# A change to a kernel

A Trainium2 kernel in raw Bass. Each change is traced through the code before it is run; then its result is given, and at the end why.

## The inputs

From the reference program:

~~~python
D_MODEL = 1024
BATCH = 1
SEQ = 1024
DEPTH = 2
N_MIXERS = 2
N_HEADS = 8
HEAD_DIM = 64
V_DIM = 2 * HEAD_DIM
Q_BLOCK = 128
ROPE_THETA = 10000.0
CONV_WIDTH = 3
D_FF = 2816
RMS_EPS = 1e-5
N_ATTN_LAYERS = (DEPTH + N_MIXERS - 1) // N_MIXERS
N_CONV_LAYERS = (DEPTH + N_MIXERS - 2) // N_MIXERS
kernel_name = 'hybrid_diffattn_shortconv_encoder'
_drawn_inputs = setup_inputs
def setup_inputs(seed: int = 0) -> dict:
    key = jax.random.key(seed)
    ks = jax.random.split(key, 24)
    def nrm(k, shape, scale):
        return jax.random.normal(k, shape, dtype=jnp.float32) * scale
    NA, NC, L = N_ATTN_LAYERS, N_CONV_LAYERS, DEPTH
    x = nrm(ks[0], (BATCH, SEQ, D_MODEL), 1.0)
    positions = jnp.broadcast_to(jnp.arange(SEQ, dtype=jnp.int32), (BATCH, SEQ))
    return {
        'x': x,
        'positions': positions,
        'attn_norm_g': 1.0 + nrm(ks[1], (NA, D_MODEL), 0.02),
        'attn_w_qkv': nrm(ks[2], (NA, D_MODEL, 3 * D_MODEL), D_MODEL ** -0.5),
        'attn_lambda_q1': nrm(ks[3], (NA, HEAD_DIM), 0.1),
        'attn_lambda_k1': nrm(ks[4], (NA, HEAD_DIM), 0.1),
        'attn_lambda_q2': nrm(ks[5], (NA, HEAD_DIM), 0.1),
        'attn_lambda_k2': nrm(ks[6], (NA, HEAD_DIM), 0.1),
        'attn_subln_g': 1.0 + nrm(ks[7], (NA, V_DIM), 0.02),
        'attn_w_o': nrm(ks[8], (NA, D_MODEL, D_MODEL), D_MODEL ** -0.5),
        'conv_norm_g': 1.0 + nrm(ks[9], (NC, D_MODEL), 0.02),
        'conv_w_in': nrm(ks[10], (NC, D_MODEL, 3 * D_MODEL), D_MODEL ** -0.5),
        'conv_w': nrm(ks[11], (NC, CONV_WIDTH, D_MODEL), CONV_WIDTH ** -0.5),
        'conv_w_out': nrm(ks[12], (NC, D_MODEL, D_MODEL), D_MODEL ** -0.5),
        'ffn_norm_g': 1.0 + nrm(ks[13], (L, D_MODEL), 0.02),
        'ffn_w_up': nrm(ks[14], (L, D_MODEL, 2 * D_FF), D_MODEL ** -0.5),
        'ffn_conv_w': nrm(ks[15], (L, CONV_WIDTH, 2 * D_FF), CONV_WIDTH ** -0.5),
        'ffn_conv_b': nrm(ks[16], (L, 2 * D_FF), 0.02),
        'ffn_w_down': nrm(ks[17], (L, D_FF, D_MODEL), D_FF ** -0.5),
        'final_norm_g': 1.0 + nrm(ks[18], (D_MODEL,), 0.02),
    }
def setup_inputs(seed=0):
    import zlib
    import numpy as np
    out = dict(_drawn_inputs(seed))
    spreads = {}
    factors = {'attn_lambda_q2': 35.789,
     'attn_subln_g': 2.86,
     'conv_norm_g': 2.721,
     'ffn_norm_g': 2.842,
     'ffn_conv_b': 2.929,
     'final_norm_g': 8.422}
    for name, (base, spread) in spreads.items():
        noise = np.random.default_rng([zlib.crc32(name.encode()), seed]).standard_normal(out[name].shape)
        drawn = base * np.exp(spread * noise) if base else spread * noise
        out[name] = __import__('jax').numpy.asarray(drawn.astype(out[name].dtype))
    for name, factor in factors.items():
        out[name] = (out[name] * factor).astype(out[name].dtype)
    return out
~~~

## The kernel

This version passes the check below. Parts that the changes do not touch are left out, as marked.

~~~python
from contextlib import ExitStack
import numpy as np
import concourse.bass as bass
from concourse import mybir
F32 = mybir.dt.float32
F32R = mybir.dt.float32r
I32 = mybir.dt.int32
ALU = mybir.AluOpType
ACT = mybir.ActivationFunctionType
AX_X = mybir.AxisListType.X
P = 128
D = 1024
S = 1024
KT = D // P
HALF = 512
DFF = 2816
FT = DFF // P
HEADS = 8
HD = 64
VD = 2 * HD
QT = S // P
# ... lines 22 to 44 left out
KP = KT // 2
# ... lines 46 to 52 left out
def wait(eng, sem, value):
    if isinstance(value, int) and value <= 0:
        return
    eng.wait_ge(sem, value)
def build(nc, x_in, positions, weights, ups, params_in, consts_in, lams_in, out):
    ctx = ExitStack()
    with ctx:
        def sb(name, shape, dt=F32, stack=ctx):
            return stack.enter_context(nc.sbuf_tensor(name, shape, dt))
        def sem(name):
            return ctx.enter_context(nc.semaphore(name))
        q_dram = [nc.dram_tensor(f"q{w}_scratch", (HEADS, P, S), F32, kind="Internal").ap() for w in ("h", "l")]
        k_dram = [nc.dram_tensor(f"k{w}_scratch", (HEADS, P, S), F32, kind="Internal").ap() for w in ("h", "l")]
        v_dram = [nc.dram_tensor(f"v{w}_scratch", (HEADS, P, S), F32, kind="Internal").ap() for w in ("h", "l")]
# ... lines 67 to 77 left out
        K = 1024
        XR = (nc.sbuf_base + 63) // 64 * 64
        AR = XR + 32 * K
        ER = AR + 168 * K
        def at(name, shape, where, dt=F32):
            return nc.alloc_sbuf_tensor_at(name, shape, dt, offset=where)
        X = at("X", [P, KT, S], XR)
        XGh = at("XGh", [P, KT, S], AR, F32R)
        XGl = at("XGl", [P, KT, S], AR + 32 * K, F32R)
        cu = at("cu", [P, S + 2], AR + 64 * K)
        R = at("R", [P, S], AR + 80 * K)
        Yh = at("Yh", [P, KT, S], AR + 84 * K, F32R)
        Yl = at("Yl", [P, KT, S], AR + 116 * K, F32R)
        Xr = at("Xr", [P, 4, S], XR + 16 * K, F32R)
        sq = at("sq", [P, 2, S], AR + 152 * K)
        acc = at("acc", [P, S], AR + 160 * K)
        Wst = [at(f"Wst{t}", [P, 2, 1024], ER + 8 * K * t, F32R) for t in range(2)]
        pos_land = at("pos_land", [P, S], AR + 72 * K, I32)
        W_more = at("W_more", [P, 2, 1024], AR + 40 * K, F32R)
        Wraw_more = at("Wraw_more", [P, 1024], AR + 44 * K)
        Wraw = [at(f"Wraw{t}", [P, 1024], ER + 8 * K * t + 4 * K) for t in range(2)]
        XB = [at(f"XB{t}", [P, 2, 7, HALF], AR + 28 * K * t, F32R) for t in range(KP)]
        XBf = [at(f"XBf{t}", [P, 2, 7, HALF], AR + 28 * K * t) for t in range(KP)]
        U1 = [at(f"U1_{t}", [P, 2, 4, HALF], AR + w * K, F32R) for t, w in enumerate((152, 112))]
        U1f = [at(f"U1f_{t}", [P, 2, 4, HALF], AR + w * K) for t, w in enumerate((152, 112))]
        U2 = [at(f"U2_{t}", [P, 2, 3, HALF], AR + w * K, F32R) for t, w in enumerate((140, 128))]
        U2f = [at(f"U2f_{t}", [P, 2, 3, HALF], AR + w * K) for t, w in enumerate((140, 128))]
        rawg = at("rawg", [P, S + 2], XR + 4 * K)
        rawv = at("rawv", [P, S + 2], XR + 4 * K + 4160)
        sP1, sP5, sU2 = (at(f"sP{t}", [P, HALF], XR + 4 * K + 8320 + 2 * K * t) for t in range(3))
        Tg = at("Tg", [P, S], XR + 10 * K + 8320)
        Tv = at("Tv", [P, S], XR + 14 * K + 8320)
        FR = at("FR", [P, S], XR + 28 * K)
        S4f = at("S4f", [P, HALF], ER + 16 * K)
        U2h_first = at("U2h_first", [P, 3, HALF], ER, F32R)
        U2l_first = at("U2l_first", [P, HALF], ER + 6 * K, F32R)
        h_rest = [0, 8, 16, 24, 92] + [36 + 8 * t for t in range(7)] + [92 + 8 * t for t in range(7)]
        h_at = [[144, 152, 160] + h_rest, [116, 124, 132] + h_rest]
        Hs = [[at(f"H{l}_{t}", [P, 2, S], AR + w * K, F32R) for t, w in enumerate(h_at[l])] for l in range(2)]
        Hf = [[at(f"Hf{l}_{t}", [P, S], AR + w * K + 4 * K) for t, w in enumerate(h_at[l])] for l in range(2)]
        y_at = [(140, 144), (148, 152), (156, 160), (164, 84), (88, 92), (96, 100), (104, 108), (128, 132)]
        y_last = (3, 4, 5, 6, 0, 1, 2, 7)
        Ys = [[at(f"Y{t}_{w}", [P, S], AR + where * K, F32R) for w, where in enumerate(y_at[t])] for t in range(KT)]
        Yf = [at(f"Yf{t}", [P, S], AR + y_at[t][1] * K) for t in range(KT)]
# ... lines 122 to 124 left out
        q_hl, k_hl, v_hl = ([Yh[:, t, :], Yl[:, t, :]] for t in range(3))
        P0 = [X[:, 0, :], X[:, 1, :]]
        P1_last = at("P1_last", [P, S], AR + 148 * K)
# ... lines 128 to 134 left out
        KK, QQ, VV = head_tiles(XGh, Xr, Yh, Yl)
        def is_first(h):
            return isinstance(h, int) and h == 0
        def is_last(h):
            return isinstance(h, int) and h == HEADS - 1
# ... lines 140 to 146 stand in the diff
        ot = osb
        dg = at("dg", [P, HALF], ER + 16 * K)[:, :]
# ... lines 149 to 155 stand in the diff
        def gcol(norm, kt):
            return par[:, C_NORM + norm * KT + kt:C_NORM + norm * KT + kt + 1]
        w_in = [sem("w_in0"), sem("w_in1")]
        w_hi, w_lo, tile_done = sem("w_hi"), sem("w_lo"), sem("tile_done")
        y_head = sem("y_head_read")
        x_in_sem = [sem(f"x_in{k}") for k in range(KT)]
        x_again = [sem(f"x_again{k}") for k in range(2)]
        x_st = [sem(f"x_stored{k}") for k in range(KT)]
        h_in = [sem(f"h_in{k}") for k in range(8)]
        par_in = sem("par_in")
        small_in, ones_set, pos_in = sem("small_in"), sem("ones_set"), sem("pos_in")
        lam_ch = sem("lam_ch")
        stored = sem("stored")
        N = [dict(x=sem(f"n{n}_x_final"), hi=sem(f"n{n}_hi"), lo=sem(f"n{n}_lo"), sq=sem(f"n{n}_sq"),
                  used=sem(f"n{n}_sq_used")) for n in range(5)]
        sum_done, sum_read, r_made, first_s3 = sem("norm_sum"), sem("norm_sum_read"), sem("norm_r"), sem("first_s3")
        G = [dict(cp=sem(f"g{l}_copied"), t=sem(f"g{l}_t_made")) for l in range(3)]
        final_out, last_half = sem("final_out"), sem("last_half")
        v_out, rot_read, rot_sum = sem("v_out"), sem("rot_read"), sem("rot_sum")
        vt_done, q_out, k_out = sem("vt_done"), sem("q_out"), sem("k_out")
        q_st, k_st, v_st = sem("q_stored"), sem("k_stored"), sem("v_stored")
        tab, sin_done = sem("rotary_tables"), sem("sin_done")
        lam_sum, lam_exp, lam_done = sem("lam_sum"), sem("lam_exp"), sem("lam_done")
        k_in, q_in, v_in = sem("k_landed"), sem("q_landed"), sem("v_landed")
        kh_made, kl_made, qh_made, ql_made = sem("kh_made"), sem("kl_made"), sem("qh_made"), sem("ql_made")
# ... lines 181 to 187 stand in the diff
        yh_made, yl_made = sem("yh_made"), sem("yl_made")
        cu_made, ct_mid, ct_made = sem("cu_made"), sem("ct_mid"), sem("ct_made")
        cy_made, cy_st, cyh, cyl = sem("cy_made"), [sem(f"cy_stored{t}") for t in range(2)], sem("cyh_made"), sem("cyl_made")
        y_in = [sem(f"y_in{t}") for t in range(KT - 2)]
        F = {k: sem(f"ffn_{k}") for k in ("a0", "a1", "b0", "b1", "sums", "hi", "lo", "mm", "out", "ev", "rn", "mid",
# ... lines 193 to 196 left out
        def load_tile(eng, n, s, cols=1024):
            wait(eng, tile_done, n - 1)
            eng.dma_start(Wraw[s][:, 0:cols], weights[bass.ds(n, 1), :, 0:cols].rearrange("a p n -> p (a n)")
                          ).then_inc(w_in[s], 16)
        def split_hi(act, n_half, s, cols=1024, more=False):
            act.wait_ge(w_in[s], 16 * (n_half + 1))
            w, raw = (W_more, Wraw_more) if more else (Wst[s], Wraw[s])
            act.activation(w[:, 0, 0:cols], raw[:, 0:cols], ACT.Copy).then_inc(w_hi, 1)
        def split_lo(pool, n, s, cols=1024, more=False):
            pool.wait_ge(w_hi, n + 1)
            w, raw = (W_more, Wraw_more) if more else (Wst[s], Wraw[s])
            pool.tensor_tensor(w[:, 1, 0:cols], raw[:, 0:cols], w[:, 0, 0:cols].bitcast(F32), ALU.subtract
# ... lines 209 to 215 left out
        def products(pe, ps, wh, wl, mh, ml, first, last):
            for w, m, begin in ((wh, mh, first), (wh, ml, False), (wl, mh, False)):
                for h in range(2):
                    ins = pe.matmul(ps[:, h * HALF:(h + 1) * HALF], w, m[:, h * HALF:(h + 1) * HALF],
                                    start=begin, stop=last and w is wl)
            return ins
        def full_job(pe, n, s, ps_slot, mh, ml, ready=None, head=False, more=False):
            pe.wait_ge(w_lo, n + 1)
            w = W_more if more else Wst[s]
            for kt in range(KT):
                if ready is not None:
                    pe.wait_ge(ready[0], kt + 1)
                    pe.wait_ge(ready[1], kt + 1)
                c = slice(kt * P, (kt + 1) * P)
                ins = products(pe, slot(ps_slot), w[:, 0, c], w[:, 1, c], mh[:, kt, :], ml[:, kt, :],
                               kt == 0, kt == KT - 1)
                if head and kt == KT - 3:
                    ins.then_inc(y_head, 1)
            ins.then_inc(tile_done, 1)
        def square_sum(pe, n):
            src = X[:, 0, :] if 0 < n < 4 else acc[:, :]
            pe.wait_ge(N[n]["used"], KT - 1)
            for h in range(2):
                ins = pe.matmul(slot(3)[:, h * HALF:(h + 1) * HALF], ones[:, :], src[:, h * HALF:(h + 1) * HALF],
                                start=True, stop=True)
            ins.then_inc(sum_done, 1)
# ... lines 242 to 246 left out
        def norm_hi(act, n, kt):
            x_ready(act, n, kt)
            act.activation(XGh[:, kt, :], X[:, kt, :], ACT.Copy, scale=gcol(n, kt)).then_inc(N[n]["hi"], 1)
        def norm_square(act, n, kt):
            x_ready(act, n, kt)
            wait(act, N[n]["used"], kt - 2)
# ... lines 253 to 258 left out
        def norm_lo(dve, n, kt):
            dve.wait_ge(N[n]["hi"], kt + 1)
            dve.scalar_tensor_tensor(out=XGl[:, kt, :], in0=X[:, kt, :], scalar=gcol(n, kt),
                                     in1=XGh[:, kt, :].bitcast(F32), op0=ALU.mult, op1=ALU.subtract
                                     ).then_inc(N[n]["lo"], 1)
        def norm_sum(eng, n, kt):
            eng.wait_ge(N[n]["sq"], kt + 1)
            wait(eng, N[n]["used"], kt - 1)
            eng.tensor_tensor(acc[:, :], acc[:, :], sq[:, kt % 2, :], ALU.add).then_inc(N[n]["used"], 1)
        def norm_factor(act, n):
# ... lines 269 to 271 left out
            act.activation(dst[:, :], slot(3), ACT.Ln, bias=epsb[:, 0:1], scale=1.0 / D).then_inc(sum_read, 1)
# ... lines 273 to 284 left out
        def run_steps(step, last):
# ... lines 286 to 288 left out
            for ii in range(QT, last + 1):
                step(HEADS - 1, ii, tail=True)
        def bank(p, role):
            b = (p % 2, 2 if p else 1, 3 if p else 4)[role]
            return PS[:, b * HALF:(b + 1) * HALF]
        def conv_ps(kind):
            return slot(2 + kind)
        def down_slot(j):
            return slot((1, 0, 2, 3)[j % 4])
# ... lines 298 to 302 left out
        def _(sp):
# ... lines 304 to 311 left out
            def whole(dram, h):
                return dram[bass.ds(h, 1)].rearrange("a p n -> p (a n)")
# ... lines 314 to 317 left out
            def load_k(h, parity):
                for c in range(2):
                    for w in range(2):
                        for half in range(2):
                            load_rows(KK[parity][w][c].bitcast(F32), half, k_dram[w], h, c, k_in)
            def load_q(h, qs):
                for c in range(2):
# ... lines 325 to 340 stand in the diff
                    sp.dma_start(whole(k_dram[w], h), k_hl[w].bitcast(F32)).then_inc(k_st, 16)
            def qkv_head(h, a):
                n = h * 3
                load_tile(sp, n + 2, a % 2)
# ... lines 345 to 378 left out
            store_k(HEADS - 2)
            for n in (T_WO, T_WO + 1):
                load_tile(sp, n, n % 2)
            store_q(HEADS - 1)
            store_k(HEADS - 1)
            sp.wait_ge(vt_done, HEADS)
            sp.wait_ge(v_st, 32)
            load_v(0, 0)
            store_v(HEADS - 1)
            def load_head(h, parity, first=False):
                if not first:
                    sp.wait_ge(s_done, 16 * (h - 1))
                sp.wait_ge(k_in, 128 * h)
                sp.wait_ge(k_st, 32 * (h + 1))
                load_k(h, parity)
                sp.wait_ge(q_in, 64 * h)
                sp.wait_ge(q_st, 32 * (h + 1))
                load_q(h, parity)
                if not first:
                    sp.wait_ge(pv_done, 2 * (h - 1))
                sp.wait_ge(v_in, 32 * h)
                sp.wait_ge(v_st, 32 * (h + 1))
                load_v(h, parity)
            sp.wait_ge(tile_done, T_WO)
            load_head(1, 1, True)
            for h in range(2, HEADS):
                load_head(h, h % 2)
            sp.wait_ge(s_done, 16 * (HEADS - 1))
            sp.wait_ge(pv_done, 2 * (HEADS - 1))
# ... lines 408 to 410 left out
            sp.wait_ge(pv_done, 2 * HEADS - 1)
# ... lines 412 to 527 left out
            for half in range(2):
                cols = slice(half * HALF, (half + 1) * HALF)
                for kt in range(KT):
                    sp.wait_ge(final_out, half * KT + kt + 1)
                    sp.dma_start(out[kt, :, cols], X[:, kt, cols]).then_inc(stored, 16)
            sp.wait_ge(stored, 16 * 2 * KT)
        @block.tensor
        def _(pe):
# ... lines 536 to 541 stand in the diff
            def qkv_pair(pair, first, heads=2):
                for a in range(heads):
                    h = pair * 2 + a
                    n = pair * 6 + a * 3
                    wait(pe, v_out, h)
                    full_job(pe, n, a, 0, XGh, XGl, (N[0]["hi"], N[0]["lo"]) if first and a == 0 else None)
                    wait(pe, rot_read, 2 * h - 1)
                    full_job(pe, n + 1, (a + 1) % 2, 1, XGh, XGl)
                    if first and a == 0:
                        square_sum(pe, 0)
                    wait(pe, rot_read, 2 * h)
                    full_job(pe, n + 2, a, 2, XGh, XGl)
                    if first and a == 0:
# ... lines 555 to 568 left out
            def scores(i, c):
                h, q, parity = i // QT, i % QT, i // QT % 2
# ... lines 571 to 573 left out
                wait(pe, e_done, 2 * i + c - 1)
                for half in range(2):
                    cols = slice(half * HALF, (half + 1) * HALF)
                    qs = QQ[q_set(h, parity)][c][:, q * P:(q + 1) * P]
                    pe.matmul(slot(c)[:, cols], qs, KK[parity][0][c][:, cols], start=True, stop=False)
                    ins = pe.matmul(slot(c)[:, cols], qs, KK[parity][1][c][:, cols], start=False, stop=True)
                ins.then_inc(s_done, 1)
# ... lines 581 to 586 stand in the diff
            def values(h, u, g, t, parity):
                if t == 0:
                    pe.wait_ge(al_made, 4 * u + 4)
                    wait(pe, o_copied, u)
# ... lines 591 to 602 stand in the diff
                pe.matmul(slot(3)[:, HALF:S], ones[:, :], osq, start=True, stop=True).then_inc(ss_done, 1)
            ahead = {0: (0, (0, 1)), 1: (0, (2, 3)), 5: (0, (4, 5, 6)), 6: (1, (0, 1, 2)), 7: (1, (3, 4, 5, 6))}
            def dense_ahead(a, kts):
                pe.wait_ge(w_lo, T_WO + a + 1)
                pe.wait_ge(e_done, 2 * HEADS * QT)
                for kt in kts:
                    pe.wait_ge(yh_made, 2 * kt + 2)
                    pe.wait_ge(yl_made, 2 * kt + 2)
                    c = slice(kt * P, (kt + 1) * P)
                    ins = products(pe, slot(a), Wst[a][:, 0, c], Wst[a][:, 1, c], Yh[:, kt, :], Yl[:, kt, :],
                                   kt == 0, kt == KT - 1)
                if kt == KT - 1:
                    ins.then_inc(tile_done, 1)
            def step(h, ii, tail=False):
                i = h * QT + ii
                if not tail:
                    scores(i, 1)
                if i == 0:
                    v_transpose(HEADS - 1)
# ... lines 622 to 627 stand in the diff
                    if lagged(h, q, tail):
                        values(h + q // QT, h * 2 + q // 4, q // 4 % 2, 2 * (lag - 6) + half, (h + q // QT) % 2)
                if lagged(h, ii - 2, tail):
                    transposes(i - 2, (ii - 2) % QT)
# ... lines 632 to 654 left out
            def up_weight(g, p, o, kp):
                s, c = u_set(g, p), slice(kp * P, (kp + 1) * P)
# ... lines 657 to 661 left out
            def up_product(g, p, o, kps):
                role = (0, 2, 0, 1, 0, 2, 0)[o]
                ps = bank(p, role)
                for kp in kps:
# ... lines 666 to 670 left out
                    ins = pe.matmul(ps, wl, bh, start=False, stop=kp == KP - 1, skip_group_check=True)
                return ins
            def up(g):
# ... lines 674 to 691 left out
                def half_pair(p):
# ... lines 693 to 695 left out
                    wait(pe, f["ev"], nth(g, "ev", 4 * p - 4))
# ... lines 697 to 717 left out
            def down(g, base):
                f = F
                def job(j, tiles, first, last):
# ... lines 721 to 723 left out
                    for t in tiles:
                        if m < 2:
                            pe.wait_ge(f["hl"], nth(g, "hl", t + 1))
                        k = slice((t - f0) * P, (t - f0 + 1) * P)
                        ins = products(pe, down_slot(j), Wst[s][:, 0, k], Wst[s][:, 1, k], Hs[g // 2][t][:, 0, :],
                                       Hs[g // 2][t][:, 1, :], t == f0, t == f1 - 1)
                        if g == 0 and j == len(CHUNKS) * KT - 1 and t == f0 + 2:
                            ins.then_inc(y_head, 1)
                    return ins
# ... lines 733 to 741 left out
                for j in range(2, len(CHUNKS) * KT):
                    pe.wait_ge(w_lo, base + j + 1)
                    if j < 20:
                        wait(pe, f["add"], nth(g, "add", j - 3))
# ... lines 746 to 751 left out
            def conv_out():
                def job(j, tiles, first, last):
                    s = (T_COUT + j) % 2
                    for t in tiles:
                        if j < 2:
                            pe.wait_ge(cyl, t + 1)
                        k = slice(t * P, (t + 1) * P)
                        ins = products(pe, down_slot(j), Wst[s][:, 0, k], Wst[s][:, 1, k], Ys[t][0][:, :], Ys[t][1][:, :],
                                       first and t == tiles[0], last and t == tiles[-1])
                        if j == KT - 1 and t == y_last[3]:
                            ins.then_inc(y_head, 1)
                    return ins
# ... lines 764 to 771 left out
                for j in range(2, KT):
                    pe.wait_ge(w_lo, T_COUT + j + 1)
                    wait(pe, N[3]["x"], j - 3)
                    job(j, y_last, True, True).then_inc(tile_done, 1)
            def square_half(half):
                cols = slice(half * HALF, (half + 1) * HALF)
                pe.wait_ge(N[4]["used"], KT - 1 + half)
                pe.matmul(slot(1)[:, cols], ones[:, :], acc[:, cols], start=True, stop=True).then_inc(sum_done, 1)
            def last_down(j, tiles):
                f0, s = tiles[0], (T_D1 + j) % 2
                for half in range(2):
                    cols = slice(half * HALF, (half + 1) * HALF)
                    for t in tiles:
                        k = slice((t - f0) * P, (t - f0 + 1) * P)
                        for w, m in ((0, 0), (0, 1), (1, 0)):
                            ins = pe.matmul(down_slot(j)[:, cols], Wst[s][:, w, k], Hs[1][t][:, m, cols],
# ... lines 788 to 790 left out
                    ins.then_inc((last_half, tile_done)[half], 1)
# ... lines 792 to 799 left out
        def _(act):
# ... lines 801 to 810 left out
                norm_square(act, 0, kt)
            def q_hi(h):
                act.wait_ge(q_out, h + 1)
                wait(act, q_st, h * 32)
                act.activation(q_hl[0], q_res, ACT.Copy, scale=-SCALE).then_inc(qh_made, 1)
# ... lines 816 to 822 stand in the diff
                act.activation(k_hl[0], k_res, ACT.Copy).then_inc(kh_made, 1)
            def qkv_pair(pair, first, heads=2):
                for a in range(heads):
                    h = pair * 2 + a
                    for j in range(3):
# ... lines 828 to 833 left out
                        if first and c == 0:
                            norm_factor(act, 0)
                        if first and c == 1:
# ... lines 837 to 854 left out
            def step(h, ii, tail=False):
                i = h * QT + ii
                if not tail:
                    act.wait_ge(nb_done, 2 * i + 1)
                    wait(act, a_done, i - 1)
                    act.activation(P0[ii % 2], slot(0), ACT.Exp, bias=nb[:, 2 * (ii % 2):2 * (ii % 2) + 1],
                                   scale=-1.0, accum_out=rsum[:, 0, ii:ii + 1]).then_inc(e_done, 1)
                if lagged(h, ii - 2, tail):
                    q = (ii - 2) % QT
# ... lines 864 to 871 stand in the diff
                    act.activation(P1[i % 3], slot(1), ACT.Exp, bias=nb[:, 2 * (ii % 2) + 1:2 * (ii % 2) + 2],
                                   scale=-1.0, accum_out=rsum[:, 1, ii:ii + 1]).then_inc(e_done, 1)
                if i == 0:
                    v_hi(HEADS - 1)
                    w_hi_static(T_WO + 1)
                if on(h, ii - 11, tail):
                    u = h * 2 + (ii - 11) // 4
                    act.wait_ge(ss_done, u + 1)
                    act.activation(z, slot(3)[:, HALF:S], ACT.Ln, scale=EPS).then_inc(ln_done, 1)
                    act.wait_ge(ln_done, u + 1)
                    act.activation(z, z, ACT.Exp, scale=-0.5).then_inc(z_done, 1)
                if on(h, ii - 9, tail):
                    u = h * 2 + (ii - 9) // 4
                    act.wait_ge(pv_done, u + 1)
                    wait(act, o_scaled, u)
                    act.activation(osq, slot(3)[:, 0:HALF], ACT.Square, scale=(VD * EPS) ** -0.5).then_inc(o_sq, 1)
                    wait(act, yl_made, u)
                    act.activation(osb, slot(3)[:, 0:HALF], ACT.Copy, scale=lam[:, 5:6]).then_inc(o_copied, 1)
                if on(h, ii - 12, tail):
                    u = h * 2 + (ii - 12) // 4
                    act.wait_ge(o_scaled, u + 1)
                    act.activation(Yh[:, u // 2, u % 2 * HALF:(u % 2 + 1) * HALF], ot, ACT.Copy
# ... lines 894 to 896 left out
            def copied(g, p, role, mm, dst, ev):
                act.wait_ge(F["mm"], nth(g, "mm", 7 * p + mm))
                wait(act, F["ev"], nth(g, "ev", 4 * (p - 1) + ev))
                act.activation(dst[:, :], bank(p, role), ACT.Copy).then_inc(F["out"], 1)
            def spread(g, kt, between=None):
# ... lines 902 to 908 left out
                act.activation(dst, X[:, kt, :].rearrange("p (a n) -> p a n", a=2), ACT.Copy, scale=gcol(n, kt)
                               ).then_inc(G[g]["cp"], 1)
                if between is not None:
                    w_hi_static(between)
                if kt % 2 == 0:
                    act.wait_ge(G[g]["t"], 5 * i + 2)
                    act.activation(XB[i][:, 0, 0:2, :], XBf[i][:, 1, 0:2, :], ACT.Copy).then_inc(N[n]["hi"], 1)
                else:
                    act.wait_ge(G[g]["t"], 5 * i + (3 if kt == KT - 1 else 5))
                    if kt < KT - 1:
                        act.activation(XB[i][:, 0, 2:7, :], XBf[i][:, 1, 2:7, :], ACT.Copy).then_inc(N[n]["hi"], 1)
                    else:
                        act.activation(XB[i][:, 0, 2:4, :], XBf[i][:, 1, 2:4, :], ACT.Copy).then_inc(N[n]["hi"], 1)
# ... lines 922 to 925 left out
                        act.activation(XB[i][:, 0, 4:7, :], XBf[i][:, 1, 4:7, :], ACT.Copy).then_inc(N[n]["hi"], 1)
# ... lines 927 to 929 left out
            def up_hi(g, p, part):
                f, s = F, u_set(g, p)
                if part == 0:
                    act.wait_ge(f["sums"], nth(g, "sums", 4 * p + 2))
                    act.activation(U1[s][:, 0, :, :], U1f[s][:, 1, :, :], ACT.Copy).then_inc(f["hi"], 1)
                else:
                    act.wait_ge(f["sums"], nth(g, "sums", 4 * p + 4))
                    act.activation(U2[s][:, 0, :, :], U2f[s][:, 1, :, :], ACT.Copy).then_inc(f["hi"], 1)
            def first_hi(g):
# ... lines 939 to 941 left out
                act.activation(U2h_first[:, 0, :], U2f[s][:, 1, 1, :], ACT.Copy)
                act.activation(U2h_first[:, 1, :], S4f[:, :], ACT.Copy)
                act.activation(U2h_first[:, 2, :], U2f[s][:, 1, 2, :], ACT.Copy).then_inc(f["hi"], 1)
# ... lines 945 to 957 left out
            def ffn(g, base):
                f, n, l = F, g + 1, g // 2
                def middle(p, kind):
                    act.wait_ge(f["rn"], nth(g, "rn", 2 * p + kind + 1))
                    wait(act, f["h"], nth(g, "h", p))
# ... lines 963 to 968 left out
                def h_hi(t):
                    act.wait_ge(h_in[t % 8], 16 * (l * len(range(t % 8, FT, 8)) + t // 8 + 1))
                    act.activation(Hs[l][t][:, 0, :], Hf[l][t][:, :], ACT.Copy).then_inc(f["hh"], 1)
# ... lines 972 to 1011 left out
            def conv():
                f, g = F, CONV
                def middle(p):
                    act.wait_ge(cu_made, p // 3 * 2 + p % 3 + 1)
                    wait(act, cy_made, p // 3 * 2)
                    act.activation(conv_ps(p % 3), rawg[:, 1:S + 1], ACT.Copy, scale=conv_col(p // 3 * 2 + p % 3, 1)
                                   ).then_inc(ct_mid, 1)
                def y_hi(t):
# ... lines 1020 to 1025 left out
                    act.activation(Ys[t][0][:, :], src[:, :], ACT.Copy).then_inc(cyh, 1)
# ... lines 1027 to 1056 left out
            def last_square(half):
                cols = slice(half * HALF, (half + 1) * HALF)
                act.wait_ge(N[4]["x"], KT + half)
                act.wait_ge(N[4]["used"], KT - 3)
                act.activation(sq[:, 1, cols], X[:, KT - 1, cols], ACT.Square).then_inc(N[4]["sq"], 1)
            def last_factor(half):
                cols = slice(half * HALF, (half + 1) * HALF)
                act.wait_ge(sum_done, 5 + half)
                act.activation(R[:, cols], slot(1)[:, cols], ACT.Ln, bias=epsb[:, 0:1], scale=1.0 / D
                               ).then_inc(sum_read, 1)
                act.wait_ge(sum_read, 5 + half)
                act.activation(R[:, cols], R[:, cols], ACT.Exp, scale=-0.5).then_inc(r_made, 1)
# ... lines 1069 to 1073 left out
        def _(dve):
# ... lines 1075 to 1081 left out
            def value_out(h, done):
                dve.wait_ge(tile_done, done)
                wait(dve, vt_done, h)
                dve.tensor_tensor(v_res, slot(0), R[:, :], ALU.mult).then_inc(v_out, 1)
            def tabled(count, ins):
                ins.then_inc(tab, 1)
# ... lines 1088 to 1114 left out
            dve.scalar_tensor_tensor(out=lam[:, 4:5], in0=lam[:, 3:4], scalar=-LAMBDA_INIT, in1=lam[:, 2:3],
                                     op0=ALU.add, op1=ALU.subtract).then_inc(lam_done, 1)
# ... lines 1117 to 1119 left out
            def rotate(n_done, n_rot, ps_slot, res, out_sem, before, count):
                dve.wait_ge(tile_done, n_done)
                wait(dve, before, count)
                dve.tensor_tensor(rot_a, slot(ps_slot), cos_r, ALU.mult).then_inc(rot_sum, 1)
                for q in range(4):
                    o, i = slice(32 * q, 32 * q + 32), slice(32 * (q ^ 1), 32 * (q ^ 1) + 32)
                    ins = dve.tensor_tensor(rot_b[o], slot(ps_slot)[i], sin_r[o], ALU.mult)
                ins.then_inc(rot_read, 1)
                dve.wait_ge(rot_sum, n_rot)
                dve.wait_ge(rot_read, n_rot)
                dve.tensor_tensor(res, rot_a, rot_b, ALU.add).then_inc(out_sem, 1)
            def q_lo(h):
                dve.wait_ge(qh_made, h + 1)
# ... lines 1133 to 1140 stand in the diff
            def qkv_head(h):
                if not is_first(h):
                    value_out(h, 3 * h + 1)
                rotate(3 * h + 2, 2 * h + 1, 1, q_res, q_out, kl_made, h)
# ... lines 1145 to 1157 left out
            def minimum(i, ii, c):
                b = 2 * (ii % 2) + c
                dve.wait_ge(s_done, 2 * i + c + 1)
                dve.tensor_reduce(nb[:, b:b + 1], slot(c), axis=AX_X, op=ALU.min).then_inc(nb_done, 1)
            def step(h, ii, tail=False):
# ... lines 1163 to 1165 left out
                if lagged(h, ii - 1, tail):
                    dve.wait_ge(e_done, 2 * i)
                    wait(dve, co_done, 2 * i - 2)
# ... lines 1169 to 1175 left out
                    dve.wait_ge(co_done, 2 * i)
                    dve.scalar_tensor_tensor(out=P1[(i - 1) % 3], in0=P1[(i - 1) % 3], scalar=coef[:, 3:4],
                                             in1=P0[q % 2], op0=ALU.mult, op1=ALU.add).then_inc(a_done, 1)
# ... lines 1179 to 1186 stand in the diff
                dve.tensor_tensor(X[:, kt, :], ps, X[:, kt, :], ALU.add).then_inc(N[norm]["x"], 1)
                if norm < 4 and kt:
                    norm_lo(dve, norm, kt - 1)
                elif norm == 4 and kt > 1:
                    norm_sum(dve, norm, kt - 1)
            def operands(g, kt):
# ... lines 1193 to 1195 left out
                def lo(a, b, count):
                    dve.wait_ge(N[n]["hi"], count)
                    dve.tensor_tensor(XB[i][:, 1, a:b, :], XBf[i][:, 1, a:b, :], XB[i][:, 0, a:b, :].bitcast(F32),
                                      ALU.subtract).then_inc(N[n]["lo"], 1)
                dve.wait_ge(G[g]["cp"], kt + 1)
                if kt % 2 == 0:
                    for j in (O_T2, O_T1):
                        dve.tensor_tensor(o(j), o(O_T3), o(O_B11), ALU.subtract).then_inc(made, 1)
# ... lines 1204 to 1206 left out
                else:
                    dve.wait_ge(made, 5 * i + 2)
                    dve.tensor_tensor(o(O_T2), o(O_B22), o(O_T2), ALU.subtract).then_inc(made, 1)
                    dve.tensor_tensor(o(O_T3), o(O_B22), o(O_T3), ALU.subtract).then_inc(made, 1)
                    dve.wait_ge(made, 5 * i + 3)
                    dve.tensor_tensor(o(O_T4), o(O_B21), o(O_T2), ALU.subtract).then_inc(made, 1)
# ... lines 1213 to 1218 left out
            def x_add(g, kt):
# ... lines 1220 to 1222 left out
                ps = down_slot(kt) if g else slot(kt % 2)
# ... lines 1224 to 1229 left out
            lower, upper = slice(1, HALF + 1), slice(HALF + 1, S + 1)
            def pads(g):
                dve.wait_ge(N[g + 1]["used"], KT - 4)
                for t in (rawg, rawv):
                    dve.memset(t[:, 0:1], 0.0)
                    ins = dve.memset(t[:, S + 1:S + 2], 0.0)
                ins.then_inc(F["pad"], 1)
# ... lines 1237 to 1249 left out
            def c21(g, p):
# ... lines 1251 to 1253 left out
                dve.tensor_tensor(rawv[:, lower], bank(p, 0), FR[:, 0:HALF], ALU.mult).then_inc(F["ev"], 1)
            def normed(g, p):
                dve.wait_ge(F["ev"], nth(g, "ev", 4 * p + 3))
                dve.tensor_tensor(rawg[:, 1:S + 1], rawg[:, 1:S + 1], FR[:, :], ALU.mult).then_inc(F["rn"], 1)
                dve.tensor_tensor(rawv[:, upper], rawv[:, upper], FR[:, HALF:S], ALU.mult).then_inc(F["rn"], 1)
            dve.wait_ge(x_again[0], 16)
            dve.wait_ge(x_again[1], 16)
            def ffn(g, base):
# ... lines 1262 to 1279 left out
                def h_lo(t):
                    dve.wait_ge(f["hh"], nth(g, "hh", t + 1))
                    dve.tensor_tensor(Hs[l][t][:, 1, :], Hf[l][t][:, :], Hs[l][t][:, 0, :].bitcast(F32), ALU.subtract
# ... lines 1283 to 1317 left out
            def conv():
# ... lines 1319 to 1334 left out
                def outputs(p):
# ... lines 1336 to 1338 left out
                    for t, (dst, raw) in enumerate(((Tv, rawg), (Tg, rawv))):
                        dve.wait_ge(F["rn"], nth(g, "rn", 2 * p + t + 1))
                        wait(dve, cy_st[t], 16 * k)
# ... lines 1342 to 1369 left out
            def last_add(half):
                cols = slice(half * HALF, (half + 1) * HALF)
# ... lines 1372 to 1374 left out
            def last_sum(half):
                cols = slice(half * HALF, (half + 1) * HALF)
                dve.wait_ge(N[4]["sq"], KT + half)
                dve.wait_ge(N[4]["used"], KT - 2)
                dve.tensor_tensor(acc[:, cols], acc[:, cols], sq[:, 1, cols], ALU.add).then_inc(N[4]["used"], 1)
            def final(half, kt):
                cols = slice(half * HALF, (half + 1) * HALF)
# ... lines 1382 to 1396 left out
        def _(pool):
# ... lines 1398 to 1403 left out
            def step(h, ii, tail=False):
                i = h * QT + ii
                if lagged(h, ii - 1, tail):
# ... lines 1407 to 1410 left out
                    wait(pool, a_done, i - 1)
                    pool.tensor_tensor(coef[:, 3:4], coef[:, 1:2], rsum[:, 0, q:q + 1], ALU.mult).then_inc(co_done, 1)
                    wait(pool, dg_done, (i - 1) // 4 - 1)
                    pool.tensor_tensor(s0sq[:, q:q + 1], rsum[:, 0, q:q + 1], rsum[:, 0, q:q + 1], ALU.mult
                                       ).then_inc(s0sq_done, 1)
                if ii < QT:
                    wait(pool, a_done, i)
                if on(h, ii - 7, tail):
# ... lines 1419 to 1421 left out
                    wait(pool, sqd_done, u)
# ... lines 1423 to 1430 left out
                if on(h, ii - 13, tail):
                    u = h * 2 + (ii - 13) // 4
                    cols = slice(u % 2 * HALF, (u % 2 + 1) * HALF)
# ... lines 1434 to 1482 left out
            def square_add(g, kt):
                n = g + 1
                pool.wait_ge(N[n]["sq"], kt + 1)
                wait(pool, N[n]["used"], kt - 1)
# ... lines 1487 to 1549 left out
def kernel(x, positions, attn_norm_g, attn_w_qkv, attn_lambda_q1, attn_lambda_k1, attn_lambda_q2, attn_lambda_k2,
# ... lines 1551 to 1574 left out
    ins = {
# ... lines 1576 to 1587 left out
~~~

## The check

Each version is built for the chip and then run in the instruction-level simulator with its race detector on. The run must end, and the outputs must be finite and agree with the reference within bounds. A version can fail by a data race, a semaphore race, a deadlock, NaN or inf, wrong values, a read of memory that it has not written, or a refusal by the build. The simulator fills memory that was never written with NaN and refuses most reads of bytes that still belong to an earlier tile.

## Change 1, to the kernel above

~~~diff
--- before.py
+++ after.py
@@ -140,7 +140,11 @@
         def q_set(h, parity):
             return 2 if h == 0 else parity
         At = at("At", [P, 68, HALF], AR + 32 * K, F32R)
+        At_whole = at("At_whole", [P, 68, HALF], AR + 32 * K)
+        v_whole = at("v_whole", [P, S], AR + (84 + 8) * K)
         A_HI, A_LO = (0, 8), (16, 60)
+        SPLIT_T = KT - 2
+        split_cols, whole_cols = slice(0, SPLIT_T * P), slice(SPLIT_T * P, S)
         on_q = at("on_q", [P, 2, HALF], AR + 80 * K)
         osq, osb = on_q[:, 0, :], on_q[:, 1, :]
         z = osq
@@ -149,7 +153,12 @@
         ident4 = ident.rearrange("p (a n) -> p a n", a=1).to_broadcast([P, 4, P])
         def a_tile(where, q):
             b = where[q // 4]
-            return At[:, b:b + 8, q % 4 * P:(q % 4 + 1) * P]
+            return At[:, b:b + SPLIT_T, q % 4 * P:(q % 4 + 1) * P]
+        def a_whole_tile(q):
+            b = A_HI[q // 4]
+            return At_whole[:, b + SPLIT_T:b + KT, q % 4 * P:(q % 4 + 1) * P]
+        def by_tiles(cols):
+            return slot(2)[:, cols].rearrange("p (t n) -> p t n", n=P)
         lams = cu[:, 0:4 * HD]
         def slot(s):
             return PS[:, s * 1024:(s + 1) * 1024]
@@ -181,7 +190,7 @@
         vh_made, vl_made = sem("vh_made"), sem("vl_made")
         s_done, nb_done, e_done = sem("s_done"), sem("nb_done"), sem("e_done")
         inv_done, co_done, a_done, t_done = sem("inverse_done"), sem("coef_done"), sem("a_done"), sem("t_done")
-        ah_made, al_made = sem("ah_made"), sem("al_made")
+        ah_made, al_made, a_whole = sem("ah_made"), sem("al_made"), sem("a_whole_made")
         s0sq_done, dg_done, sqd_done = sem("s0sq_done"), sem("dg_done"), sem("squares_and_eps")
         pv_done, o_copied, o_sq, ss_done = sem("pv_done"), sem("o_copied"), sem("o_squared"), sem("ss_done")
         ln_done, z_done, o_scaled = sem("ln_done"), sem("z_done"), sem("o_scaled")
@@ -325,16 +334,19 @@
                     for w in range(2):
                         load_rows(QQ[qs][c].bitcast(F32), w, q_dram[w], h, c, q_in)
             def load_v(h, parity):
-                for w in range(2):
-                    sp.dma_start(VV[parity][w].bitcast(F32), whole(v_dram[w], h)).then_inc(v_in, 16)
+                sp.dma_start(VV[parity][0].bitcast(F32), whole(v_dram[0], h)).then_inc(v_in, 16)
+                sp.dma_start(VV[parity][1][:, split_cols].bitcast(F32), whole(v_dram[1], h)[:, split_cols]
+                             ).then_inc(v_in, 16)
             def store_q(h):
                 sp.wait_ge(ql_made, h + 1)
                 for w in range(2):
                     sp.dma_start(whole(q_dram[w], h), q_hl[w].bitcast(F32)).then_inc(q_st, 16)
             def store_v(h):
                 sp.wait_ge(vl_made, h + 1)
-                for w in range(2):
-                    sp.dma_start(whole(v_dram[w], h), v_hl[w].bitcast(F32)).then_inc(v_st, 16)
+                sp.wait_ge(vh_made, 2 * h + 2)
+                sp.dma_start(whole(v_dram[0], h), v_hl[0].bitcast(F32)).then_inc(v_st, 16)
+                sp.dma_start(whole(v_dram[1], h)[:, split_cols], v_hl[1][:, split_cols].bitcast(F32)
+                             ).then_inc(v_st, 16)
             def store_k(h):
                 sp.wait_ge(kl_made, h + 1)
                 for w in range(2):
@@ -536,6 +548,7 @@
             def v_transpose(h):
                 pe.wait_ge(v_out, h + 1)
                 wait(pe, vl_made, h)
+                wait(pe, vh_made, 2 * h)
                 for t in range(KT):
                     ins = pe.transpose(slot(3)[:, t * P:(t + 1) * P], v_res[:, t * P:(t + 1) * P], ident)
                 ins.then_inc(vt_done, 1)
@@ -581,6 +594,7 @@
             def transposes(i, q):
                 pe.wait_ge(a_done, i + 1)
                 wait(pe, al_made, i)
+                wait(pe, a_whole, i)
                 for t in range(KT):
                     ins = pe.transpose(slot(2)[:, t * P:(t + 1) * P], P1[i % 3][:, t * P:(t + 1) * P], ident)
                 ins.then_inc(t_done, 1)
@@ -591,12 +605,16 @@
                     if g == 0:
                         pe.wait_ge(v_in, 32 * (h + 1))
                 c = slice(t * P, (t + 1) * P)
-                for w, m in ((0, A_HI), (0, A_LO), (1, A_HI)):
-                    first, last = t == 0 and w == 0 and m is A_HI, t == KT - 1 and w == 1
-                    ins = pe.matmul(slot(3)[:, 0:HALF], VV[parity][w][:, c], At[:, m[g] + t, :],
-                                    start=first, stop=last)
-                if t == KT - 1:
-                    ins.then_inc(pv_done, 1)
+                if t < SPLIT_T:
+                    for w, m in ((0, A_HI), (0, A_LO), (1, A_HI)):
+                        pe.matmul(slot(3)[:, 0:HALF], VV[parity][w][:, c], At[:, m[g] + t, :],
+                                  start=t == 0 and w == 0 and m is A_HI, stop=False)
+                else:
+                    pe.wait_ge(a_whole, 4 * u + 4)
+                    ins = pe.matmul(slot(3)[:, 0:HALF], VV[parity][0][:, c].bitcast(F32),
+                                    At_whole[:, A_HI[g] + t, :], start=False, stop=t == KT - 1)
+                    if t == KT - 1:
+                        ins.then_inc(pv_done, 1)
             def subln_sum(u):
                 pe.wait_ge(sqd_done, u + 1)
                 wait(pe, ln_done, u)
@@ -622,6 +640,7 @@
                 if i == 2:
                     pe.wait_ge(rot_read, 2 * HEADS)
                     pe.wait_ge(vl_made, HEADS)
+                    pe.wait_ge(vh_made, 2 * HEADS)
                 def values_of(half):
                     lag = 6 + (ii - 6) % 4
                     q = ii - lag
@@ -816,7 +835,9 @@
             def v_hi(h):
                 act.wait_ge(vt_done, h + 1)
                 wait(act, v_st, h * 32)
-                act.activation(v_hl[0], slot(3), ACT.Copy).then_inc(vh_made, 1)
+                act.activation(v_hl[0][:, split_cols], slot(3)[:, split_cols], ACT.Copy).then_inc(vh_made, 1)
+                act.activation(v_whole[:, whole_cols], slot(3)[:, whole_cols], ACT.Copy
+                               ).then_inc(vh_made, 1)
             def k_hi(h):
                 act.wait_ge(k_out, h + 1)
                 wait(act, k_st, h * 32)
@@ -864,8 +885,8 @@
                     act.wait_ge(t_done, i - 1)
                     if q % 4 == 0:
                         wait(act, pv_done, h * 2 + (ii - 2) // 4 - 1)
-                    act.activation(a_tile(A_HI, q), slot(2).rearrange("p (t n) -> p t n", n=P), ACT.Copy
-                                   ).then_inc(ah_made, 1)
+                    act.activation(a_tile(A_HI, q), by_tiles(split_cols), ACT.Copy).then_inc(ah_made, 1)
+                    act.activation(a_whole_tile(q), by_tiles(whole_cols), ACT.Copy).then_inc(a_whole, 1)
                 if not tail:
                     act.wait_ge(nb_done, 2 * i + 2)
                     wait(act, t_done, i - 2)
@@ -1133,8 +1154,9 @@
                 dve.scalar_tensor_tensor(out=q_hl[1], in0=q_res, scalar=-SCALE, in1=q_hl[0].bitcast(F32),
                                          op0=ALU.mult, op1=ALU.subtract).then_inc(ql_made, 1)
             def v_lo(h):
-                dve.wait_ge(vh_made, h + 1)
-                dve.tensor_tensor(v_hl[1], slot(3), v_hl[0].bitcast(F32), ALU.subtract).then_inc(vl_made, 1)
+                dve.wait_ge(vh_made, 2 * h + 2)
+                dve.tensor_tensor(v_hl[1][:, split_cols], slot(3)[:, split_cols], v_hl[0][:, split_cols].bitcast(F32),
+                                  ALU.subtract).then_inc(vl_made, 1)
             def k_lo(h):
                 dve.wait_ge(kh_made, h + 1)
                 dve.tensor_tensor(k_hl[1], k_res, k_hl[0].bitcast(F32), ALU.subtract).then_inc(kl_made, 1)
@@ -1179,8 +1201,9 @@
                 if lagged(h, ii - 2, tail):
                     q = (ii - 2) % QT
                     dve.wait_ge(ah_made, i - 1)
-                    dve.tensor_tensor(a_tile(A_LO, q), slot(2).rearrange("p (t n) -> p t n", n=P),
-                                      a_tile(A_HI, q).bitcast(F32), ALU.subtract).then_inc(al_made, 1)
+                    dve.wait_ge(a_whole, i - 1)
+                    dve.tensor_tensor(a_tile(A_LO, q), by_tiles(split_cols), a_tile(A_HI, q).bitcast(F32),
+                                      ALU.subtract).then_inc(al_made, 1)
             run_steps(step, 9)
             def add_and_norm(kt, ps, jobs, norm):
                 dve.wait_ge(tile_done, jobs)
~~~

### Trace

**Step 1. The hunks.**
- New names: `At_whole` (F32, same bytes as `At`), `v_whole` (F32, AR+92K), `SPLIT_T` = 6, `split_cols` = 0:768, `whole_cols` = 768:1024.
- `a_tile` shrinks to 6 tiles; `a_whole_tile` and `by_tiles` are added.
- New semaphore `a_whole`.
- `load_v` and `store_v`: the lo part moves 768 columns; the store also waits on `vh_made`.
- `v_transpose`, `transposes` and the `i == 2` block on TensorE: added waits.
- `values`: tiles 6 and 7 use one F32 matmul into `slot(3)[:, 0:HALF]`.
- `v_hi` and the ScalarE `step`: one copy becomes two, out of `slot(3)` and `slot(2)`.
- `v_lo` and the VectorE `step`: narrower subtracts, changed waits.

**Step 2. Does `v_whole` lie on `v_hl[0]`?** `Yh` starts at AR+84K with 4 KiB per tile (1024 × 4 bytes). `v_hl[0]` is `Yh[:, 2, :]`, at AR+92K, which equals 84+8. Columns 768:1024 cover AR+95K to AR+96K, the tail of that tile. The address is right, and no space is added.

**Step 3. Who writes those bytes, and under which name are they read?** `v_hi` writes columns 0:768 as `Yh` and 768:1024 as `v_whole`. `store_v` reads `v_hl[0].bitcast(F32)` over all 1024 columns as `Yh`. So 1 KiB per partition is read under `Yh` while its last writer is `v_whole`.

The passing code has the same pattern at equal offsets. `Wraw[t]` is filled by DMA at ER+8K·t+4K, which is `Wst[t][:, 1, :]`, but there each read names the tensor that wrote. A closer case is `pool.tensor_tensor(w[:, 1, ...], raw, ...)`, and again the later matmul reads `w`, the writer. These cases do not show a read across names.

The check refuses "most reads of bytes that still belong to an earlier tile". Before head 0's store, does anything write `Yh[:, 2, 768:1024]` as `Yh`? In the printed lines `q_hl` and `k_hl` touch tiles 0 and 1, and the old full-width `v_hi` copy was the writer of tile 2. That writer now stops at column 768. The `Yh` writes of the attention output come after all QKV heads. `head_tiles` is left out, but its loads follow the stores. The first `store_v` therefore reads 256 columns under `Yh` that were written only under `v_whole`. This suspicion stays open.

**Step 4. `At_whole` names.** ScalarE writes `At_whole[:, b+6:b+8, q%4*128...]` with b = 0 or 8, that is rows 6, 7, 14, 15. TensorE reads `At_whole[:, A_HI[g]+t, :]` for t = 6, 7: the same rows, under the same name, all four column blocks written by queries 4u..4u+3. Rows 0:6 and 8:14 (hi), 16:22 and 60:66 (lo) stay under `At`. Writer and reader agree here, which sets `v_whole` apart as the only split name.

**Step 5. DRAM and the V landing tiles.** `v_dram[1]` is stored and loaded on 0:768 only, so its unwritten tail is never read. `VV[parity][1][:, c]` is read for t < 6, with c ending at 768. `VV[parity][0]` is loaded whole. Each function still issues two DMAs of 16, so `v_in` and `v_st` advance 32 per head, matching `32 * (h + 1)` and `h * 32`.

**Step 6. `vh_made` counts.** It now reaches 2h+2 after head h: 2, 8 after head 3, 16 after head 7.
- `v_lo(h)` waits 2h+2, so VectorE reads `slot(3)` after both ScalarE copies, and the two never share bank 7.
- `v_transpose(h)` waits `vl_made` ≥ h and `vh_made` ≥ 2h: for h = 1, values 1 and 2, both from head 0.
- `store_v(7)` waits 8 and 16; the `i == 2` wait is 16, met after `v_hi(7)` at ScalarE's i == 0.
- Both increments come from ScalarE, a strict FIFO queue per the Trainium skill, "PSUM — Partial Sum Buffer", and every printed wait is an even value. Other waits on `vh_made` may sit in omitted lines.
- The second copy falls behind `wait(act, v_st, h * 32)`, so it follows the previous store's read.

No cycle arises.

**Step 7. `slot(2)` between three engines.** At step i ScalarE copies tile i−2 after `t_done` ≥ i−1, raising `ah_made` and `a_whole` to i−1. VectorE waits for both at i−1 (1 at i = 2, 33 at i = 34, 64 at i = 65). `slot(2)` is banks 4 and 5; columns 512:768 (VectorE) and 768:1024 (ScalarE) share bank 5, and `dve.wait_ge(a_whole, i - 1)` separates them. `transposes(j)` waits `al_made` ≥ j and `a_whole` ≥ j, both given by tile j−1, before overwriting the slot. That closes the bank question.

**Step 8. Overwriting `At_whole` against `values`.** The wait `pv_done` ≥ u−1 precedes both copies at q % 4 == 0. For u = 2 (rows 6, 7 again) it needs 1, given by group 0's last matmul, which reads row 7. Matmuls finish in program order according to the Trainium skill, "TensorE: Matmul & The Clock Gate", so the row 6 read is covered too. The read side waits `a_whole` ≥ 4u+4: 4, 32 at u = 7, 64 at u = 15, equal to the final count.

**Step 9. Accumulation and `pv_done`.** `start` is set only at t = 0, w = 0, `A_HI`; `stop` only at t = 7. The increment still comes once per u, 16 in total, and the reload of V waits on it as `2 * (h - 1)`. The output is 512 fp32 columns, one bank.

**Step 10. Operands and values.** The new matmul has both operands F32 in SBUF, shapes [128,128] and [128,512]; `square_sum` issues a [128,512] matmul from the F32 `acc`. Whether one accumulation group may mix float32r and F32 matmuls, the Trainium skill does not say; no printed line refuses it. The V tail passes through F32 views (`v_whole`, the bitcast DMAs), so it arrives unrounded, and `At_whole` is an F32 copy. Tiles 6 and 7 thus give a full product, at least as exact as the three-term split.

**Step 11. Weighing.** Semaphore counts, PSUM banks and the arithmetic all close. The open item is step 3: the first `store_v` reads `Yh[:, 2, 768:1024]`, written only as `v_whole`, on every schedule. The physical bytes are right, so the fault depends on ownership going by tensor name, as the check's wording indicates. A build refusal of the mixed dtypes is possible but unsupported by any printed line. The forecast is a refused read at head 0's V store, with a pass as the alternative.

Verdict before the run: it reads memory that it has not written, or goes out of bounds (chance of passing: 36 in 100).

### Result

The version read memory that it had not written, or went out of bounds.

~~~text
RuntimeError: Attempt to read data for sbuf tensor Yh_54 (id: 20) accessed memory that's potentially conflicting with
  - v_whole_208 (line 83, 
~~~

## Trying a fix

Step 3 of the trace found this fault. `Yh_54` in the message is the tensor that `store_v` reads through `v_hl[0]`, and `v_whole_208` is the tensor that last wrote columns 768:1024 at AR+95K. The message is cut after "line 83". The number 20 is the id of `Yh_54`.

~~~diff
--- before.py
+++ after.py
@@ -188,5 +188,5 @@
         k_in, q_in, v_in = sem("k_landed"), sem("q_landed"), sem("v_landed")
         kh_made, kl_made, qh_made, ql_made = sem("kh_made"), sem("kl_made"), sem("qh_made"), sem("ql_made")
-        vh_made, vl_made = sem("vh_made"), sem("vl_made")
+        vh_made, vl_made, v_tail_st = sem("vh_made"), sem("vl_made"), sem("v_tail_stored")
         s_done, nb_done, e_done = sem("s_done"), sem("nb_done"), sem("e_done")
         inv_done, co_done, a_done, t_done = sem("inverse_done"), sem("coef_done"), sem("a_done"), sem("t_done")
@@ -345,5 +345,8 @@
                 sp.wait_ge(vl_made, h + 1)
                 sp.wait_ge(vh_made, 2 * h + 2)
-                sp.dma_start(whole(v_dram[0], h), v_hl[0].bitcast(F32)).then_inc(v_st, 16)
+                sp.dma_start(whole(v_dram[0], h)[:, whole_cols], v_whole[:, whole_cols]).then_inc(v_tail_st, 16)
+                sp.wait_ge(v_tail_st, 16 * (h + 1))
+                sp.dma_start(whole(v_dram[0], h)[:, split_cols], v_hl[0][:, split_cols].bitcast(F32)
+                             ).then_inc(v_st, 16)
                 sp.dma_start(whole(v_dram[1], h)[:, split_cols], v_hl[1][:, split_cols].bitcast(F32)
                              ).then_inc(v_st, 16)
~~~

Each part of the hi tile is now stored under the name that wrote it. The tail store finishes before the two `v_st` stores are issued, so every wait on `v_st` covers it and 32 per head stays true, left-out waits included. No new SBUF is used, and one semaphore is added. The remaining risk is a hidden second fault: the F32 matmuls inside a float32r accumulation group, or a left-out wait on `vh_made`. Chance of passing: 77 in 100.

The patched version passed the check.

The pass confirms the split store by name, and the F32 matmuls inside the float32r group; the patched version was not run on a chip. The same bytes move as before, but with more order than needed: `sp.wait_ge(v_tail_st, 16 * (h + 1))` gives up the overlap of the tail store with the two `v_st` stores and holds SP's later work. That wait lets the `v_st` counts stay. No run tested it alone.

## Why change 1 failed

The rule comes from the message: the simulator tracks SBUF bytes by tensor name and refuses most reads under one name of bytes last written under another, this DMA store's among them.

Before the change the full-width store was safe because `act.activation(v_hl[0], slot(3), ACT.Copy)` wrote the whole tile under the name that the store reads.

By the code, only the checker objects (chip not run): `sp.wait_ge(vh_made, 2 * h + 2)` already orders the store after both copies. The patch therefore only quiets the check: it stores the same bytes, each part under the name that wrote it.

The trace in hindsight. Step 3 decided it, on the address that step 2 worked out.

The message settles the doubt of step 11: ownership goes by tensor name. The build doubt of step 10 is settled too. The failing version was built and began to run, and the patched version keeps the F32 matmul in the same accumulation group as the float32r ones, with values within bounds in the simulator; on a chip this is not run.

Step 3 leaned on the left-out `head_tiles`, and step 6 on there being no other `vh_made` waits in left-out lines.

To carry over. When a change adds a second SBUF tensor at the offset of an existing one and moves part of a write to the new name, check that every later read of those columns, DMA stores included, uses the name that wrote them last. If a DMA is split for this, recount every wait on its semaphore, or give the new part a semaphore of its own and see that each wait on the old one still covers it.
